# A change to a kernel

A Trainium2 kernel in raw Bass. Each change is traced through the code before it is run; then its result is given, and at the end why.

## The inputs

From the reference program:

~~~python
D_MODEL = 1024
BATCH = 1
SEQ = 1024
DEPTH = 1
DEC_BATCH = 1
DEC_SEQ = 32
PAST_LEN = 256
CHUNK = 64
Q_BLOCK = 128
SB_HEADS = 8
SB_HEAD_DIM = 64
DIFF_HEADS = 4
DIFF_HEAD_DIM = 64
SB_WIDTH = SB_HEADS * SB_HEAD_DIM
DIFF_WIDTH = DIFF_HEADS * 2 * DIFF_HEAD_DIM
MIX_WIDTH = SB_WIDTH + DIFF_WIDTH
IN_WIDTH = 3 * SB_WIDTH + 3 * DIFF_WIDTH
D_FF = 2816
RMS_EPS = 1e-6
LAMBDA_STD = 0.1
kernel_name = 'hymba_stickbreak_diffattn_macaron_step'
_drawn_inputs = setup_inputs
def setup_inputs(seed: int = 0) -> dict:
    key = jax.random.key(seed)
    ks = iter(jax.random.split(key, 40))
    f32 = jnp.float32
    def nrm(shape, scale=1.0):
        return jax.random.normal(next(ks), shape, f32) * scale
    def gain(shape):
        return 1.0 + 0.05 * nrm(shape)
    L = DEPTH
    sb_c = (L, DEC_BATCH, PAST_LEN, SB_HEADS, SB_HEAD_DIM)
    d_c = (L, DEC_BATCH, PAST_LEN, DIFF_HEADS, 2 * DIFF_HEAD_DIM)
    return {
        'x_prompt': nrm((BATCH, SEQ, D_MODEL)),
        'x_sample': nrm((DEC_BATCH, DEC_SEQ, D_MODEL)),
        'cache_sb_k': nrm(sb_c),
        'cache_sb_v': nrm(sb_c),
        'cache_diff_k': nrm(d_c),
        'cache_diff_v': nrm(d_c),
        'ff1_pre_g': gain((L, D_MODEL)),
        'ff1_w_gate': nrm((L, D_MODEL, D_FF), D_MODEL ** -0.5),
        'ff1_w_up': nrm((L, D_MODEL, D_FF), D_MODEL ** -0.5),
        'ff1_w_down': nrm((L, D_FF, D_MODEL), D_FF ** -0.5),
        'ff1_post_g': gain((L, D_MODEL)),
        'mix_pre_g': gain((L, D_MODEL)),
        'w_in': nrm((L, D_MODEL, IN_WIDTH), D_MODEL ** -0.5),
        'lam_q1': nrm((L, DIFF_HEAD_DIM), LAMBDA_STD),
        'lam_k1': nrm((L, DIFF_HEAD_DIM), LAMBDA_STD),
        'lam_q2': nrm((L, DIFF_HEAD_DIM), LAMBDA_STD),
        'lam_k2': nrm((L, DIFF_HEAD_DIM), LAMBDA_STD),
        'subln_g': gain((L, 2 * DIFF_HEAD_DIM)),
        'w_out': nrm((L, MIX_WIDTH, D_MODEL), MIX_WIDTH ** -0.5),
        'mix_post_g': gain((L, D_MODEL)),
        'ff2_pre_g': gain((L, D_MODEL)),
        'ff2_w_gate': nrm((L, D_MODEL, D_FF), D_MODEL ** -0.5),
        'ff2_w_up': nrm((L, D_MODEL, D_FF), D_MODEL ** -0.5),
        'ff2_w_down': nrm((L, D_FF, D_MODEL), D_FF ** -0.5),
        'ff2_post_g': gain((L, D_MODEL)),
        'final_g': gain((L, D_MODEL)),
    }
def setup_inputs(seed=0):
    import zlib
    import numpy as np
    out = dict(_drawn_inputs(seed))
    spreads = {}
    factors = {'lam_k1': 2.672, 'ff2_post_g': 3.592}
    for name, (base, spread) in spreads.items():
        noise = np.random.default_rng([zlib.crc32(name.encode()), seed]).standard_normal(out[name].shape)
        drawn = base * np.exp(spread * noise) if base else spread * noise
        out[name] = __import__('jax').numpy.asarray(drawn.astype(out[name].dtype))
    for name, factor in factors.items():
        out[name] = (out[name] * factor).astype(out[name].dtype)
    return out
~~~

## The kernel

This version passes the check below. Parts that the changes do not touch are left out, as marked.

~~~python
import math
from contextlib import ExitStack
import numpy as np
import concourse.bass as bass
from concourse import mybir
P = 128
D_MODEL, SEQ, DEC_SEQ, PAST = 1024, 1024, 32, 256
D_FF = 2816
HEADS_SB, HEADS_DIFF, HD = 8, 4, 64
EPS = 1e-6
LAM_INIT = 0.8 - 0.6 * math.exp(-0.3 * 0)
T = SEQ + DEC_SEQ
NT, TT = 3, T // 3
KC = D_MODEL // P
FF_ITERS = D_FF // P // 2
FF_PIECES = 6
SB_UNITS = HEADS_SB * HD // P
DIFF_UNITS = HEADS_DIFF
UNITS = SB_UNITS + DIFF_UNITS
RING = 3
# ... lines 21 to 28 left out
PIECE_IN = PIECE_FF1 + FF_PIECES * FF_ITERS
PIECE_OUT = PIECE_IN + 3 * UNITS
# ... lines 31 to 33 left out
G_SUBLN = 7 * KC
# ... lines 35 to 46 left out
def diff_tiles():
    order = list(range(1, SEQ // P, 2)) + list(range(SEQ // P - 2, -1, -2))
    tiles = []
    for i in order:
        nk = (i + 1) * P
        tiles.append(dict(q0=i * P, nq=P, k0=0, nk=nk, t0=SEQ - nk))
    tiles.append(dict(q0=SEQ, nq=DEC_SEQ, k0=SEQ, nk=KCOLS - SEQ, t0=SEQ))
# ... lines 54 to 61 left out
NBIG = sum(s["h"] is not None for s in STEPS)
# ... lines 63 to 76 left out
Q_PROMPT, K_PROMPT, Q_SAMPLE, K_SAMPLE, K_CACHE = range(NQK)
V_LOW, V_HIGH, V_SAMPLE, V_CACHE = range(NV)
TILES = diff_tiles()
NTILE = len(TILES)
# ... lines 81 to 86 stand in the diff
def v_one(t, b, n):
    return t[:, b * P:(b + n) * P]
def sample_q(t, h):
    return t[HD * h:HD * h + HD, DEC_SEQ * h:DEC_SEQ * h + DEC_SEQ]
def v_in(layout, src, n):
    return src.rearrange("p (b x d) -> p b x d", x=2, d=HD) if layout is v_pair else src
def build(nc, xT, wg1, wu1, wd1, w_mix, wg2, wu2, wd2, k_cache, v_cache, gains_d, lam_d, consts_d, dist_d,
          yT_out, kv_out):
    ctx = ExitStack()
    with ctx:
        where = [1152]
        def at(name, shape, dt, offset=None):
            size = 4 * int(np.prod(shape[1:]))
            if offset is None:
                offset = where[0]
                where[0] += -(-size // 32) * 32
# ... lines 103 to 108 stand in the diff
        wh = at("wh", [P, RING, KC, P], F32R)
        wl = at("wl", [P, RING, KC, P], F32R)
        cst = at("cst", [P, 6, P], F32)
        tri_in = where[0] - 4 * 4 * P
# ... lines 113 to 115 left out
        gains = at("gains", [P, 7 * KC + 1], F32)
# ... lines 117 to 125 left out
        ident, ones, m01, mneg = cst[:, 0, :], cst[:, 1, :], cst[:, 4, :], cst[:, 5, :]
        shared = where[0]
        resid = at("resid", [P, KC, T], F32)
        rstd = at("rstd", [P, T], F32)
        sq = at("sq", [P, 2, T], F32)
        tmp = at("tmp", [P, 2, T], F32)
# ... lines 132 to 164 left out
        psA = ctx.enter_context(nc.psum_tensor("psA", [P, 3, 512], F32))
        psB = ctx.enter_context(nc.psum_tensor("psB", [P, 3, 512], F32))
        psC = ctx.enter_context(nc.psum_tensor("psC", [P, 2, 512], F32))
# ... lines 168 to 174 left out
        def sem(name):
            return ctx.enter_context(nc.semaphore(name))
        const_in, lam_in = sem("const_in"), sem("lam_in")
        x_in = [sem(f"x_in{k}") for k in range(KC)]
        raw_in = [sem(f"raw_in{s}") for s in range(RING)]
        cache_in, dist_in, resid_in = sem("cache_in"), sem("dist_in"), sem("resid_in")
        spilled, kv_stored, y_stored = sem("spilled"), sem("kv_stored"), sem("y_stored")
        w_hi, w_ready = sem("w_hi"), sem("w_ready")
        setup_v, lam_prod, lam_sum, lam_exp, lam_half = (
            sem("setup_v"), sem("lam_prod"), sem("lam_sum"), sem("lam_exp"), sem("lam_half"))
        zeroed, y_zero = sem("zeroed"), sem("y_zero")
        sq_ready, sums, ln_done, rstd_ready = sem("sq_ready"), sem("sums"), sem("ln_done"), sem("rstd_ready")
        t_ready, xh_ready, x_ready, r_ready = sem("t_ready"), sem("xh_ready"), sem("x_ready"), sem("r_ready")
        out_sq, out_sum, out_sums, scaled_v, scaled_p = (
            sem("out_sq"), sem("out_sum"), sem("out_sums"), sem("scaled_v"), sem("scaled_p"))
        fullA, fullB, silu_done, h_done, hh_done, hl_done, y_done = (
            sem("fullA"), sem("fullB"), sem("silu_done"), sem("h_done"), sem("hh_done"), sem("hl_done"), sem("y_done"))
        proj_full, proj_out, vt_full, unit_done = (
            sem("proj_full"), sem("proj_out"), sem("vt_full"), sem("unit_done"))
        qk_hi, qk_lo, v_hi, v_lo = sem("qk_hi"), sem("qk_lo"), sem("v_hi"), sem("v_lo")
        z_full, zs_ready, u_ready, e_ready, l_ready, sp_whole, arg_whole, sp_ready, sph_ready, spl_ready = (
            sem("z_full"), sem("zs_ready"), sem("u_ready"), sem("e_ready"), sem("l_ready"), sem("sp_whole"),
            sem("arg_whole"),
            sem("sp_ready"), sem("sph_ready"), sem("spl_ready"))
        s_full, arg_ready, carried, wt_ready, wth_ready, wtl_ready, av_done, o_full, o_done = (
            sem("s_full"), sem("arg_ready"), sem("carried"), sem("wt_ready"), sem("wth_ready"), sem("wtl_ready"),
            sem("av_done"), sem("o_full"), sem("o_done"))
        dist_ready, ds_full, ds_read, nm_ready, de_done, rl_ready, c2_ready, e2_ready, dw_ready = (
            sem("dist_ready"), sem("ds_full"), sem("ds_read"), sem("nm_ready"), sem("de_done"), sem("rl_ready"),
            sem("c2_ready"), sem("e2_ready"), sem("dw_ready"))
        dt_full, dwh_ready, dwl_ready, dav_done, do_done = (
# ... lines 206 to 212 stand in the diff
            if part == V_CACHE:
# ... lines 214 to 219 stand in the diff
            return ap.rearrange("p (t c) -> p t c", t=NT)
        class Piece:
            def __init__(self, n, i=0, per=0):
                self.slot = n % RING
                self.landed = 16 * (n // RING + 1) + (16 * (per // RING)) * i
                self.count = n + 1 + per * i
        @block.sync
        def _(sp):
            def load_piece(src, piece, n_static=None):
                if n_static is None or n_static >= RING:
                    sp.wait_ge(w_ready, piece.count - RING)
                sp.dma_start(raw[:, piece.slot, :, :].rearrange("p k c -> p (k c)"), src).then_inc(raw_in[piece.slot], 16)
# ... lines 232 to 240 left out
            sp.dma_start(gains[:], gains_d).then_inc(const_in, 16)
# ... lines 242 to 251 left out
            sp.wait_ge(x_ready, 2 * KC)
# ... lines 253 to 258 left out
            def unit_dmas(unit, last=False):
# ... lines 260 to 262 left out
                for j in range(2):
                    sp.dma_start(kv_out[bass.ds(2 * unit + j, 1), :, :].rearrange("o p c -> (o p) c"),
                                 qkv[:, 1 + j, 0:T]).then_inc(kv_stored, 16)
# ... lines 266 to 278 left out
            sp.wait_ge(unit_done, 1 + DIFF_UNITS)
# ... lines 280 to 291 left out
        def split3(pe, out, wa, wb, xa, xb, start, stop, group=True):
            pe.matmul(out, wa, xa, start=start, stop=False, skip_group_check=not group)
            pe.matmul(out, wa, xb, start=False, stop=False, skip_group_check=not group)
            return pe.matmul(out, wb, xa, start=False, stop=stop, skip_group_check=not group)
        @block.tensor
        def _(pe):
            def dense(ps, piece, rh, rl_, x_base=None):
                pe.wait_ge(w_ready, piece.count)
                for k in range(KC):
                    if x_base is not None:
                        pe.wait_ge(x_ready, x_base + k + 1)
                    for wa, ra in ((wh, rh), (wh, rl_), (wl, rh)):
                        for t in range(NT):
                            last = pe.matmul(ps[:, t, 0:TT], wa[:, piece.slot, k, :], ra[:, k, t * TT:(t + 1) * TT],
                                             start=(k == 0 and wa is wh and ra is rh),
                                             stop=(k == KC - 1 and wa is wl))
                return last
# ... lines 309 to 312 left out
            def stats(norm):
                for k in range(KC):
                    pe.wait_ge(sq_ready, KC * (norm // 2) + k + 1)
                    ones_product(k % 2, k == 0, k == KC - 1).then_inc(sums, 1)
            def out_stats(norm):
# ... lines 318 to 320 left out
                pe.wait_ge(out_sq, KC * (n + 1))
                ones_product(1, False, True).then_inc(out_sums, 1)
            def ffn(base, i, n_it, x_base):
                ii = i + n_it
                piece = [Piece(base + j, i, FF_PIECES) for j in range(FF_PIECES)]
                for j in range(2):
# ... lines 327 to 330 left out
                    dense(psA, piece[2 * j], xh, xl, x_base if j == 0 else None).then_inc(fullA, 1)
# ... lines 332 to 335 left out
                    dense(psB, piece[2 * j + 1], xh, xl).then_inc(fullB, 1)
                for d in range(KC):
                    ps, full = ((psA, fullA), (psB, fullB))[d % 2]
                    if d == 0:
                        pe.wait_ge(silu_done, 6 * ii + 6)
                        pe.wait_ge(hl_done, 6 * ii + 3)
                        pe.wait_ge(w_ready, piece[5].count)
# ... lines 343 to 346 left out
                    for j in range(2):
                        for t in range(NT):
# ... lines 349 to 351 left out
                            c = slice(t * TT, (t + 1) * TT)
                            last = split3(pe, ps[:, t, 0:TT], wh[:, s, d, :], wl[:, s, d, :], hh[:, j, c], hl[:, j, c],
                                          start=j == 0, stop=j == 1)
                    last.then_inc(full, 1)
            def proj_part(unit, f, part, parts, x_base=None):
                piece = Piece(PIECE_IN + f // 3, unit, 3)
                bank = psA[:, f % 2, 0:TT]
                if part == 0:
                    if f % 3 == 0:
                        pe.wait_ge(w_ready, piece.count)
                    if f >= 2:
                        pe.wait_ge(proj_out, 9 * unit + f - 1)
                    elif f == 0 and not (isinstance(unit, int) and unit == 0):
                        pe.wait_ge(proj_out, 9 * unit)
                todo = [(k, n) for k in range(KC) for n in range(3)]
                for k, n in todo[part * len(todo) // parts:(part + 1) * len(todo) // parts]:
                    if x_base is not None and f == 0 and n == 0:
                        pe.wait_ge(x_ready, x_base + k + 1)
                    wa, xa = ((wh, xh), (wh, xl), (wl, xh))[n]
                    last = pe.matmul(bank, wa[:, piece.slot, k, :], xa[:, k, (f % 3) * TT:(f % 3 + 1) * TT],
# ... lines 372 to 377 stand in the diff
                last.then_inc(vt_full, 1)
            def sb_unit(unit, mode):
                def scores(unit, n):
                    s = STEPS[n]
                    if n >= 2:
                        pe.wait_ge(zs_ready, NSTEP * unit + n - 1)
                    elif n == 0 and mode != FIRST:
# ... lines 385 to 387 left out
                    elif n == NBIG:
                        pe.wait_ge(qk_lo, NQK * unit + K_CACHE + 1)
                    kc = slice(s["kb"] * P, (s["kb"] + 1) * P)
                    out = Z[n % 2][:, 0:s["w"]]
                    if s["h"] is None:
                        last = split3(pe, out, kh[:, kc], kl[:, kc], qsh[:], qsl[:], start=True, stop=True)
                    else:
                        r = slice(HD * s["h"], HD * s["h"] + HD)
                        qc = slice(s["c0"], s["c0"] + s["w"])
                        last = split3(pe, out, kh[r, kc], kl[r, kc], qh[r, qc], ql[r, qc], start=True, stop=True)
# ... lines 398 to 410 left out
                def values(unit, n):
                    s = STEPS[n]
                    pe.wait_ge(wtl_ready, NSTEP * unit + n + 1)
                    if s["first"] and s["h"] != 1:
                        pe.wait_ge(v_lo, NV * unit + (V_LOW, V_HIGH, V_CACHE)[s["g"]] + 1)
                        if s["g"] > 0:
                            pe.wait_ge(o_done, 3 * unit + s["g"])
                        elif mode != FIRST:
                            pe.wait_ge(o_done, 3 * unit)
# ... lines 420 to 448 left out
            def diff_unit(unit, head, filler):
                def scores(t):
# ... lines 451 to 454 left out
                    for m in range(2):
                        if t["i"] >= 1:
                            pe.wait_ge(ds_read, 2 * NTILE * head + 2 * (t["i"] - 1) + m + 1)
# ... lines 458 to 464 left out
                def turn(t, g, gn):
                    if g == 0:
                        pe.wait_ge(dw_ready, NTILE * head + t["i"] + 1)
# ... lines 468 to 471 left out
                    for x, b in enumerate(t["groups"][g]):
                        last = pe.transpose(DT[:, x * P:(x + 1) * P], maps[:, t["i"] % 2, 0, b * P:(b + 1) * P], ident)
                    last.then_inc(dt_full, 1)
                def values(t, g, gn):
# ... lines 476 to 478 left out
                    if g == 0 and t["i"] >= 2:
                        pe.wait_ge(do_done, NTILE * head + t["i"] - 1)
                    out = DO[:, (t["i"] % 2) * P:(t["i"] % 2) * P + t["nq"]]
                    for x, b in enumerate(t["groups"][g]):
                        kb = t["k0"] // P + b
                        vc, wc = slice(kb * P, (kb + 1) * P), slice(x * P, x * P + t["nq"])
# ... lines 485 to 490 stand in the diff
                        scores(TILES[tick])
                    if tick == 0:
                        pe.wait_ge(proj_out, 9 * unit + 9)
                        turn_values(VT, unit, 0, 4)
                        turn_values(DT, unit, 4, 4)
                        turn_values(DVT, unit, SEQ // P, 1)
# ... lines 497 to 511 stand in the diff
                pe.drain().then_inc(unit_done, 1)
            pe.wait_ge(const_in, 32)
            stats(0)
# ... lines 515 to 519 left out
            pe.matmul(psC[:, 0, 0:2], ones[0:HD, :], lamp[:], start=True, stop=True).then_inc(lam_sum, 1)
            stats(2)
            for f in range(9):
                proj_part(0, f, 0, 1, KC)
            sb_unit(0, FIRST)
            with pe.Fori(1, SB_UNITS) as i:
                sb_unit(i, MIDDLE)
            sb_unit(SB_UNITS, TAIL)
            pe.drain().then_inc(unit_done, 1)
            pe.wait_ge(o_done, 3 * SB_UNITS)
# ... lines 530 to 548 stand in the diff
            with pe.Fori(0, FF_ITERS) as i:
                ffn(PIECE_FF2, i, FF_ITERS, 3 * KC)
            pe.wait_ge(y_done, 8 * 2 * FF_ITERS + 7)
            out_stats(5)
            stats(6)
        @block.scalar
        def _(act):
            def split_hi(piece):
                act.wait_ge(raw_in[piece.slot], piece.landed)
                act.activation(wh[:, piece.slot, :, :], raw[:, piece.slot, :, :], ACT.Copy).then_inc(w_hi, 1)
            def root(norm):
                act.activation(tiles3(rstd[:]), bank3(psA), ACT.Ln, scale=1.0 / D_MODEL, bias=EPS).then_inc(ln_done, 1)
                act.wait_ge(ln_done, norm + 1)
                act.activation(rstd[:], rstd[:], ACT.Exp, scale=-0.5).then_inc(rstd_ready, 1)
            def square(norm, k):
                if norm > 0 or k >= 2:
                    act.wait_ge(sums, KC * (norm // 2) + k - 1)
                act.activation(sq[:, k % 2, :], resid[:, k, :], ACT.Square).then_inc(sq_ready, 1)
            def stats(norm, r_base):
                for k in range(KC):
                    act.wait_ge(r_ready, r_base + k + 1)
# ... lines 570 to 579 stand in the diff
            def ffn_norm(norm):
                act.preload_act_table_set("natural_log_exp_and_others")
                for k in range(KC):
                    act.wait_ge(y_done, 8 * (norm // 4 + 1) * FF_ITERS + k + 1)
                    out_square(norm, k)
            def x_hi(t_base):
                for k in range(KC):
                    act.wait_ge(t_ready, t_base + k + 1)
                    act.activation(xh[:, k, :], tmp[:, k % 2, :], ACT.Copy).then_inc(xh_ready, 1)
            def ffn(base, i, n_it, last=False, late=True):
                ii = i + n_it
                piece = [Piece(base + j, i, FF_PIECES) for j in range(2 * FF_PIECES)]
                def silu(j):
                    act.wait_ge(fullA, 6 * ii + j + 1)
                    for t in range(NT):
                        c = slice(t * TT, (t + 1) * TT)
                        act.activation(tmp[:, j, c], psA[:, t, 0:TT], ACT.Silu).then_inc(silu_done, 1)
                def hidden_hi(j):
                    for t in range(NT):
                        c = slice(t * TT, (t + 1) * TT)
                        act.wait_ge(h_done, 6 * ii + 3 * j + t + 1)
                        act.activation(hh[:, j, c], tmp[:, j, c], ACT.Copy).then_inc(hh_done, 1)
# ... lines 602 to 633 left out
            act.activation(lame[:], psC[:, 0, 0:2], ACT.Exp).then_inc(lam_exp, 1)
            x_hi(T_SPLIT_MIX)
            def proj_evac(unit, f):
                act.wait_ge(proj_full, 9 * unit + f + 1)
                act.activation(qkv[:, f // 3, (f % 3) * TT:(f % 3 + 1) * TT], psA[:, f % 2, 0:TT], ACT.Copy,
                               scale=HD ** -0.5 if f < 3 else 1.0).then_inc(proj_out, 1)
# ... lines 640 to 676 left out
            def sb_unit(unit, mode):
                def sp_hi(unit, n):
# ... lines 679 to 684 left out
                    act.activation(sph_of(n), u_of(n), ACT.Copy).then_inc(sph_ready, 1)
                def weight_exp(unit, n):
                    act.wait_ge(arg_ready, NSTEP * unit + n + 1)
                    act.activation(zs_of(n), zs_of(n), ACT.Exp).then_inc(wt_ready, 1)
                def soft_exp(unit, n):
                    act.wait_ge(u_ready, NSTEP * unit + n + 1)
                    act.activation(u_of(n), u_of(n), ACT.Exp).then_inc(e_ready, 1)
                def weight_hi(unit, n):
# ... lines 693 to 697 left out
                    act.activation(wth_of(n), zs_of(n), ACT.Copy).then_inc(wth_ready, 1)
                def soft_ln(unit, n):
                    act.wait_ge(e_ready, NSTEP * unit + n + 1)
                    act.activation(u_of(n), u_of(n), ACT.Ln, bias=1.0).then_inc(l_ready, 1)
                for tick in ticks(mode):
# ... lines 703 to 709 left out
                    if tick == 1:
                        split_hi(Piece(PIECE_IN + 5, unit, 3))
                        v_high(unit, V_LOW, v_pair, VT)
                    elif tick == 2:
                        qk_high(unit, Q_SAMPLE)
                    elif tick == 3:
                        v_high(unit, V_HIGH, v_pair, VT)
                    elif tick == 4:
                        qk_high(unit, K_SAMPLE)
                    elif tick == 5:
                        v_high(unit, V_SAMPLE, v_pair, VT)
                    elif tick == 7:
                        v_high(unit, V_CACHE, v_pair)
                    elif tick == 8:
                        qk_high(unit, K_CACHE)
                    if tick and tick % 3 == 0:
                        next_evac(unit, tick // 3 - 1)
                    if tick and tick % 9 == 0:
                        split_hi(Piece(PIECE_IN + 3 + tick // 9 - 1, unit + 1, 3))
                    if tick == NBIG:
# ... lines 730 to 735 stand in the diff
                    act.wait_ge(nm_ready, NTILE * head + t["i"] + 1)
                    for m in range(2):
                        act.activation(maps[:, s, m, 0:t["nk"]], maps[:, s, m, 0:t["nk"]], ACT.Exp, bias=nm[:, s, m:m + 1],
                                       accum_out=ls[:, s, m:m + 1]).then_inc(de_done, 1)
                def turned_hi(t, g, gn):
# ... lines 741 to 744 left out
                    act.activation(dwh[:, gn % 2, 0:w], DT[:, 0:w], ACT.Copy).then_inc(dwh_ready, 1)
                gn = 0
                for tick in range(NTILE + 1):
# ... lines 748 to 753 left out
                    elif tick == NTILE and filler:
                        act.wait_ge(ds_full, 2 * NTILE * head + 2 * NTILE)
# ... lines 756 to 761 left out
                    if tick < NTILE:
# ... lines 763 to 766 left out
                    if tick == 0:
                        split_hi(Piece(PIECE_IN + 5, unit, 3))
                        qk_high(unit, Q_SAMPLE, pair=False)
                    elif tick == 1:
                        qk_high(unit, K_SAMPLE)
                        v_high(unit, V_CACHE, v_one)
                        qk_high(unit, K_CACHE)
                    if filler and 0 < tick < NTILE:
# ... lines 775 to 780 stand in the diff
                    act.wait_ge(zeroed, 5)
                proj_evac(0, f)
                if f % 3 == 2:
                    split_hi(Piece(PIECE_IN + 3 + f // 3))
# ... lines 785 to 787 left out
            with act.Fori(1, SB_UNITS) as i:
                sb_unit(i, MIDDLE)
            sb_unit(SB_UNITS, TAIL)
            with act.Fori(0, DIFF_UNITS - 1) as i:
# ... lines 792 to 820 stand in the diff
            act.preload_act_table_set("silu_and_others")
            with act.Fori(0, FF_ITERS - 1) as i:
                ffn(PIECE_FF2, i, FF_ITERS)
            ffn(PIECE_FF2, FF_ITERS - 1, FF_ITERS, last=True)
# ... lines 825 to 828 left out
        def _(dve):
            dve.sem_inc(y_done, 8)
            def split_lo(piece):
                dve.wait_ge(w_hi, piece.count)
                dve.tensor_tensor(wl[:, piece.slot, :, :], raw[:, piece.slot, :, :], wh[:, piece.slot, :, :].bitcast(F32),
                                  ALU.subtract).then_inc(w_ready, 1)
            def x_split(norm, g, x_base):
                dve.wait_ge(rstd_ready, norm + 1)
                def scaled(k):
                    if k >= 2:
                        dve.wait_ge(x_ready, x_base + k - 1)
                    dve.scalar_tensor_tensor(tmp[:, k % 2, :], resid[:, k, :], gains[:, KC * g + k:KC * g + k + 1],
                                             rstd[:], ALU.mult, ALU.mult).then_inc(t_ready, 1)
                def low(k):
                    dve.wait_ge(xh_ready, x_base + k + 1)
                    dve.tensor_tensor(xl[:, k, :], tmp[:, k % 2, :], xh[:, k, :].bitcast(F32), ALU.subtract).then_inc(x_ready, 1)
# ... lines 845 to 849 left out
            def square_sum(norm, k):
                n = norm // 2
                dve.wait_ge(out_sq, KC * n + k + 1)
                if k >= 2:
                    dve.wait_ge(out_sum, (KC - 2) * n + k - 1)
                dve.tensor_tensor(sq[:, 0, :], sq[:, 0, :], sq[:, 1, :], ALU.add).then_inc(out_sum, 1)
            def post(norm, g):
                n = norm // 2
                dve.wait_ge(rstd_ready, norm + 1)
                def add(k):
# ... lines 860 to 863 left out
                    dve.scalar_tensor_tensor(resid[:, k, :], y[:, k, :], gains[:, KC * g + k:KC * g + k + 1],
                                             resid[:, k, :], ALU.mult, ALU.add).then_inc(r_ready, 1)
                for k in range(KC):
                    if k < POST_DVE:
                        dve.tensor_tensor(y[:, k, :], y[:, k, :], rstd[:], ALU.mult).then_inc(scaled_v, 1)
# ... lines 869 to 871 left out
            def ffn(base, i, n_it, last=False, norm=None):
                ii = i + n_it
                piece = [Piece(base + j, i, FF_PIECES) for j in range(2 * FF_PIECES)]
                def hidden(j):
                    dve.wait_ge(fullB, 6 * ii + j + 1)
                    for t in range(NT):
                        c = slice(t * TT, (t + 1) * TT)
                        dve.wait_ge(silu_done, 6 * ii + 3 * j + t + 1)
                        dve.tensor_tensor(tmp[:, j, c], psB[:, t, 0:TT], tmp[:, j, c], ALU.mult).then_inc(h_done, 1)
# ... lines 881 to 891 left out
                for d in range(KC):
                    ps, full = ((psA, fullA), (psB, fullB))[d % 2]
# ... lines 894 to 947 left out
            def sb_unit(unit, mode):
# ... lines 949 to 972 left out
                    masked(unit, n, dve.tensor_tensor(zs_of(n), zs_of(n), S[s["bank"]][:, s["off"]:s["off"] + s["w"]],
                                                      ALU.subtract), zs_of(n), mneg, ALU.min, arg_whole, arg_ready)
                def sp_lo(unit, n):
                    dve.wait_ge(sph_ready, NSTEP * unit + n + 1)
                    dve.tensor_tensor(spl_of(n), u_of(n), sph_of(n).bitcast(F32), ALU.subtract).then_inc(spl_ready, 1)
                def weight_lo(unit, n):
                    dve.wait_ge(wth_ready, NSTEP * unit + n + 1)
                    dve.tensor_tensor(wtl_of(n), zs_of(n), wth_of(n).bitcast(F32), ALU.subtract).then_inc(wtl_ready, 1)
                def output(unit, n):
                    s = STEPS[n]
                    if s["last"] and s["h"] != 0:
                        dve.wait_ge(av_done, NSTEP * unit + n + 1)
                        w = 512 if s["h"] is not None else DEC_SEQ
                        dve.tensor_copy(y[:, bass.ds(unit, 1), s["g"] * 512:s["g"] * 512 + w],
                                        O[:, 0:w].rearrange("p (o c) -> p o c", o=1)).then_inc(o_done, 1)
                for tick in ticks(mode):
# ... lines 989 to 991 left out
                    if mode != TAIL:
                        if tick == 2:
                            v_low(unit, V_LOW, v_pair, VT)
                            split_lo(Piece(PIECE_IN + 5, unit, 3))
                        elif tick == 3:
                            qk_low(unit, Q_SAMPLE)
                        elif tick == 4:
                            v_low(unit, V_HIGH, v_pair, VT)
                        elif tick == 5:
                            qk_low(unit, K_SAMPLE)
                        elif tick == 6:
                            v_low(unit, V_SAMPLE, v_pair, VT)
                        elif tick == 8:
                            v_low(unit, V_CACHE, v_pair)
                        elif tick == 9:
                            qk_low(unit, K_CACHE)
                        elif tick == NBIG:
                            qk_low(unit + 1, Q_PROMPT)
                        elif tick == NBIG + 1:
                            qk_low(unit + 1, K_PROMPT)
                        if tick > 9 and tick % 9 == 1:
# ... lines 1013 to 1018 stand in the diff
                dve.tensor_scalar(dist[:], dist[:], 0.25, None, ALU.mult).then_inc(dist_ready, 1)
                dve.wait_ge(dist_ready, head + 1)
                def biased(t):
                    s = t["i"] % 2
                    if t["i"] >= 2:
                        dve.wait_ge(dw_ready, NTILE * head + t["i"] - 1)
                    for m in range(2):
                        dve.wait_ge(ds_full, 2 * NTILE * head + 2 * t["i"] + m + 1)
                        dve.sem_inc(held, 1)
                        dve.tensor_tensor_reduce(maps[:, s, m, 0:t["nk"]],
                                                 DS[m].rearrange("p a b -> p (a b)")[:, 0:t["nk"]],
                                                 dist[:, t["t0"]:t["t0"] + t["nk"]], 1.0, -3.0e38, ALU.add, ALU.max,
                                                 mx[:, s, m:m + 1]).then_inc(ds_read, 1)
                    dve.wait_ge(ds_read, 2 * NTILE * head + 2 * t["i"] + 2)
                    dve.tensor_scalar(nm[:, s, :], mx[:, s, :], -1.0, None, ALU.mult).then_inc(nm_ready, 1)
                def turned_lo(t, g, gn):
                    w = P * len(t["groups"][g])
                    dve.wait_ge(dwh_ready, NGRP * head + gn + 1)
                    dve.tensor_tensor(dwl[:, gn % 2, 0:w], DT[:, 0:w], dwh[:, gn % 2, 0:w].bitcast(F32),
                                      ALU.subtract).then_inc(dwl_ready, 1)
                def weights(t):
                    s, i = t["i"] % 2, t["i"]
                    dve.wait_ge(de_done, 2 * NTILE * head + 2 * i + 2)
                    dve.reciprocal(rl[:, s, :], ls[:, s, :]).then_inc(rl_ready, 1)
                    dve.wait_ge(rl_ready, NTILE * head + i + 1)
                    dve.tensor_tensor(c2[:, s, :], rl[:, s, 1:2], neglam[:], ALU.mult).then_inc(c2_ready, 1)
                    dve.wait_ge(c2_ready, NTILE * head + i + 1)
                    dve.tensor_scalar(maps[:, s, 1, 0:t["nk"]], maps[:, s, 1, 0:t["nk"]], c2[:, s, :], None,
                                      ALU.mult).then_inc(e2_ready, 1)
                    dve.wait_ge(e2_ready, NTILE * head + i + 1)
                    dve.scalar_tensor_tensor(maps[:, s, 0, 0:t["nk"]], maps[:, s, 0, 0:t["nk"]], rl[:, s, 0:1],
                                             maps[:, s, 1, 0:t["nk"]], ALU.mult, ALU.add).then_inc(dw_ready, 1)
                def output(t, gn):
# ... lines 1052 to 1054 left out
                    dve.tensor_copy(y[:, bass.ds(unit, 1), t["q0"]:t["q0"] + t["nq"]],
                                    DO[:, (t["i"] % 2) * P:(t["i"] % 2) * P + t["nq"]].rearrange("p (o c) -> p o c", o=1)
                                    ).then_inc(do_done, 1)
                gn = 0
                for tick in range(NTILE + 2):
# ... lines 1060 to 1064 left out
                    if tick < NTILE:
# ... lines 1066 to 1070 left out
                    if 1 <= tick <= NTILE:
# ... lines 1072 to 1075 left out
                    if tick < NTILE:
                        weights(TILES[tick])
                    if tick == 0:
                        split_lo(Piece(PIECE_IN + 5, unit, 3))
                        qk_low(unit, Q_SAMPLE, pair=False)
                    elif tick == 1:
                        qk_low(unit, K_SAMPLE)
                        v_low(unit, V_CACHE, v_one)
# ... lines 1084 to 1089 stand in the diff
                qk_low(0, j)
            sb_unit(0, FIRST)
            with dve.Fori(1, SB_UNITS) as i:
                sb_unit(i, MIDDLE)
            sb_unit(SB_UNITS, TAIL)
# ... lines 1095 to 1118 stand in the diff
            with dve.Fori(0, FF_ITERS - 1) as i:
                ffn(PIECE_FF2, i, FF_ITERS)
            ffn(PIECE_FF2, FF_ITERS - 1, FF_ITERS, last=True, norm=5)
            post(5, G_FF2_POST)
            dve.wait_ge(rstd_ready, 7)
            for k in range(KC):
                dve.scalar_tensor_tensor(y[:, k, :], resid[:, k, :], gains[:, KC * G_FINAL + k:KC * G_FINAL + k + 1],
                                         rstd[:], ALU.mult, ALU.mult).then_inc(t_ready, 1)
        @block.gpsimd
        def _(pool):
            pool.memset(y[:], 0.0).then_inc(y_zero, 1)
            def post(norm):
                pool.wait_ge(rstd_ready, norm + 1)
                for k in range(POST_DVE, KC):
                    pool.tensor_tensor(y[:, k, :], y[:, k, :], rstd[:], ALU.mult).then_inc(scaled_p, 1)
            post(1)
            pool.wait_ge(spilled, 16 * KC)
            pool.memset(qkv[:, :, T:TP], 0.0).then_inc(zeroed, 1)
# ... lines 1137 to 1156 left out
    before = k < q
# ... lines 1158 to 1215 left out
~~~

## The check

Each version is built for the chip and then run in the instruction-level simulator with its race detector on. The run must end, and the outputs must be finite and agree with the reference within bounds. A version can fail by a data race, a semaphore race, a deadlock, NaN or inf, wrong values, a read of memory that it has not written, or a refusal by the build. The simulator fills memory that was never written with NaN and refuses most reads of bytes that still belong to an earlier tile.

## Change 1, to the kernel above

~~~diff
--- before.py
+++ after.py
@@ -81,6 +81,10 @@
 NGRP = sum(len(t["groups"]) for t in TILES)
 T_SPLIT_FF1, T_SPLIT_MIX, T_SUB = 0, KC, 2 * KC
 T_SPLIT_FF2, T_FINAL = T_SUB + DIFF_UNITS, T_SUB + DIFF_UNITS + KC
+EARLY = 2
+EARLY_TICK = 5
+OUT_ORDER = [0, EARLY, 1] + list(range(EARLY + 1, KC))
+SUB_TILES = NT * (DIFF_UNITS - 1)
 POST_DVE = 4
 def v_pair(t, b, n):
     return t.rearrange("p (b x d) -> p b x d", x=3, d=HD)[:, b:b + n, 0:3:2, :]
@@ -103,6 +107,7 @@
             return nc.alloc_sbuf_tensor_at(name, shape, dt, offset=offset)
         xh = at("xh", [P, KC, T], F32R)
         xl = at("xl", [P, KC, T], F32R)
+        roots, squares = (at(n, [P, DIFF_UNITS, T], F32, 1152 + 4 * T * (SB_UNITS + c)) for n, c in (("roots", 0), ("squares", KC)))
         y_at = where[0]
         y = at("y", [P, KC, T], F32)
         raw = at("raw", [P, RING, KC, P], F32)
@@ -206,7 +211,8 @@
             sem("dt_full"), sem("dwh_ready"), sem("dwl_ready"), sem("dav_done"), sem("do_done"))
         sub_sq, sub_sum, sub_ln, sub_rstd, sub_t = (
             sem("sub_sq"), sem("sub_sum"), sem("sub_ln"), sem("sub_rstd"), sem("sub_t"))
-        wo_full, wo_out = sem("wo_full"), sem("wo_out")
+        early_full, early_out, wo_full, wo_out = (
+            sem("early_full"), sem("early_out"), sem("wo_full"), sem("wo_out"))
         held = sem("held")
         block = ctx.enter_context(nc.Block())
         def v_part(part, bank):
@@ -214,6 +220,14 @@
                 return SEQ // P + 1, 2, kvc[:, 1, :]
             n = 1 if part == V_SAMPLE else 4
             return 4 * part, n, bank[:, 0:n * P]
+        def sub_squares(e):
+            return squares[:, e, :]
+        def sub_rstd_of(e):
+            return roots[:, e, :]
+        def sub_bank(m):
+            return psA[:, m % 2, 0:TT] if m < SUB_TILES else (psC[:, 0, 0:TT], psC[:, 1, 0:TT], psA[:, 2, 0:TT])[m - SUB_TILES]
+        def tile(t):
+            return slice(t * TT, (t + 1) * TT)
         def bank3(ps):
             return ps[:, :, 0:TT]
         def tiles3(ap):
@@ -372,6 +386,39 @@
                                      start=(k, n) == todo[0], stop=(k, n) == todo[-1])
                 if part == parts - 1:
                     last.then_inc(proj_full, 1)
+            def sub_sums(e):
+                pe.wait_ge(sub_sq, e + 1)
+                for t in range(NT):
+                    m = NT * e + t
+                    if 2 <= m < SUB_TILES:
+                        pe.wait_ge(sub_ln, m - 1)
+                    pe.matmul(sub_bank(m), ones, sub_squares(e)[:, tile(t)], start=True, stop=True).then_inc(sub_sum, 1)
+            def early_bank(w):
+                return psA[:, (SUB_TILES + w) % 2, 0:TT]
+            def out_products(bank, d, t, chunks, start, stop):
+                slot = Piece(PIECE_OUT + d).slot
+                for k in chunks:
+                    for n, (wa, xa) in enumerate(((wh, xh), (wh, xl), (wl, xh))):
+                        last = pe.matmul(bank, wa[:, slot, k, :], xa[:, k, tile(t)],
+                                         start=start and (k, n) == (0, 0), stop=stop and (k, n) == (chunks[-1], 2))
+                return last
+            def last_head(bank, d, t):
+                return split3(pe, bank, wh[:, Piece(PIECE_OUT + d).slot, KC - 1, :], wl[:, Piece(PIECE_OUT + d).slot, KC - 1, :],
+                              xh[:, KC - 1, tile(t)], xl[:, KC - 1, tile(t)], True, True)
+            def out_part(w, part, parts):
+                if part == 0:
+                    if w == 0:
+                        pe.wait_ge(x_ready, 3 * KC - 1)
+                    pe.wait_ge(w_ready, Piece(PIECE_OUT + w // NT).count)
+                    if w < 2:
+                        pe.wait_ge(sub_ln, SUB_TILES + w - 1)
+                    else:
+                        pe.wait_ge(early_out, w - 1)
+                n = KC - 1
+                last = out_products(early_bank(w), w // NT, w % NT, range(part * n // parts, (part + 1) * n // parts),
+                                    part == 0, part == parts - 1)
+                if part == parts - 1:
+                    last.then_inc(early_full, 1)
             def turn_values(bank, unit, b0, n):
                 for b in range(n):
                     last = pe.transpose(bank[:, b * P:(b + 1) * P], qkv[:, 2, (b0 + b) * P:(b0 + b + 1) * P], ident)
@@ -485,6 +532,14 @@
                         last = split3(pe, out, vh[:, vc], vl[:, vc], dwh[:, gn % 2, wc], dwl[:, gn % 2, wc],
                                       start=g == 0 and x == 0, stop=b == t["groups"][-1][-1])
                     last.then_inc(dav_done, 1)
+                def fill(tick, half):
+                    if filler:
+                        if tick < NTILE:
+                            proj_part(unit + 1, tick, half, 2)
+                    elif half == 0 and 0 < tick < DIFF_UNITS:
+                        sub_sums(tick - 1)
+                    elif tick >= EARLY_TICK:
+                        out_part(tick - EARLY_TICK, half, 2)
                 gn = 0
                 for tick in range(NTILE + 1):
                     if tick < NTILE:
@@ -497,15 +552,13 @@
                     t = TILES[tick - 1] if tick else None
                     if t:
                         turn(t, 0, gn)
-                    if filler and tick < NTILE:
-                        proj_part(unit + 1, tick, 0, 2)
+                    fill(tick, 0)
                     if t:
                         values(t, 0, gn)
                         gn += 1
                         if len(t["groups"]) > 1:
                             turn(t, 1, gn)
-                    if filler and tick < NTILE:
-                        proj_part(unit + 1, tick, 1, 2)
+                    fill(tick, 1)
                     if t and len(t["groups"]) > 1:
                         values(t, 1, gn)
                         gn += 1
@@ -530,19 +583,30 @@
             with pe.Fori(0, DIFF_UNITS - 1) as i:
                 diff_unit(i + SB_UNITS, i, True)
             diff_unit(UNITS - 1, DIFF_UNITS - 1, False)
-            for d in range(DIFF_UNITS):
-                pe.wait_ge(sub_sq, d + 1)
-                if d >= 2:
-                    pe.wait_ge(sub_ln, d - 1)
-                ps = (psA, psB)[d % 2]
-                for t in range(NT):
-                    last = pe.matmul(ps[:, t, 0:TT], ones, sq[:, d % 2, t * TT:(t + 1) * TT], start=True, stop=True)
-                last.then_inc(sub_sum, 1)
+            for w in range(NTILE + 1 - EARLY_TICK, NT * EARLY):
+                out_part(w, 0, 1)
+            for t in range(NT):
+                if t == 0:
+                    pe.wait_ge(w_ready, Piece(PIECE_OUT + EARLY).count)
+                    pe.wait_ge(do_done, NTILE * DIFF_UNITS)
+                elif t == 1:
+                    sub_sums(DIFF_UNITS - 1)
+                out_products(psB[:, t, 0:TT], EARLY, t, range(KC - 1), True, False)
             pe.wait_ge(x_ready, 3 * KC)
-            for d in range(KC):
-                if d >= 2:
-                    pe.wait_ge(wo_out, d - 1)
-                dense((psA, psB)[d % 2], Piece(PIECE_OUT + d), xh, xl).then_inc(wo_full, 1)
+            for n, d in enumerate(OUT_ORDER):
+                ps = (psA, psB)[n % 2]
+                if n == 0:
+                    pe.wait_ge(early_out, NT * EARLY)
+                    pe.wait_ge(sub_ln, NT * DIFF_UNITS)
+                elif n >= 2:
+                    pe.wait_ge(wo_out, n - 1)
+                if d <= EARLY:
+                    for t in range(NT):
+                        last = out_products(ps[:, t, 0:TT], d, t, [KC - 1], False, True) if d == EARLY else \
+                            last_head(ps[:, t, 0:TT], d, t)
+                    last.then_inc(wo_full, 1)
+                else:
+                    dense(ps, Piece(PIECE_OUT + d), xh, xl).then_inc(wo_full, 1)
             pe.wait_ge(wo_out, KC - 1)
             out_stats(3)
             stats(4)
@@ -570,10 +634,10 @@
                     square(norm, k)
                 act.wait_ge(sums, KC * (norm // 2 + 1))
                 root(norm)
-            def out_square(norm, k):
+            def out_square(norm, k, chunk=None):
                 if k >= 2:
                     act.wait_ge(out_sum, (KC - 2) * (norm // 2) + k - 1)
-                act.activation(sq[:, min(k, 1), :], y[:, k, :], ACT.Square).then_inc(out_sq, 1)
+                act.activation(sq[:, min(k, 1), :], y[:, k if chunk is None else chunk, :], ACT.Square).then_inc(out_sq, 1)
             def out_root(norm):
                 act.wait_ge(out_sums, norm // 2 + 1)
                 root(norm)
@@ -730,6 +794,23 @@
                         act.wait_ge(z_full, NSTEP * unit + NBIG)
                         qk_high(unit + 1, Q_PROMPT)
                         qk_high(unit + 1, K_PROMPT)
+            def sub_square(e):
+                act.activation(sub_squares(e), y[:, SB_UNITS + e, :], ACT.Square).then_inc(sub_sq, 1)
+            def sub_root(e):
+                for t in range(NT):
+                    act.wait_ge(sub_sum, NT * e + t + 1)
+                    act.activation(sub_rstd_of(e)[:, tile(t)], sub_bank(NT * e + t), ACT.Ln, scale=1.0 / P,
+                                   bias=EPS).then_inc(sub_ln, 1)
+                act.wait_ge(sub_ln, NT * e + NT)
+                act.activation(sub_rstd_of(e), sub_rstd_of(e), ACT.Exp, scale=-0.5).then_inc(sub_rstd, 1)
+            def out_hi(d):
+                act.activation(xh[:, d, :], y[:, d, :], ACT.Copy).then_inc(xh_ready, 1)
+            def sub_hi(e):
+                act.wait_ge(t_ready, T_SUB + e + 1)
+                act.activation(xh[:, SB_UNITS + e, :], y[:, SB_UNITS + e, :], ACT.Copy).then_inc(xh_ready, 1)
+            def early_evac(w):
+                act.wait_ge(early_full, w + 1)
+                act.activation(y[:, w // NT, tile(w % NT)], psA[:, (SUB_TILES + w) % 2, 0:TT], ACT.Copy).then_inc(early_out, 1)
             def diff_unit(unit, head, filler):
                 def exps(t):
                     s = t["i"] % 2
@@ -775,6 +856,21 @@
                         next_evac(unit, tick - 1)
                         if tick % 3 == 0:
                             split_hi(Piece(PIECE_IN + 3 + tick // 3 - 1, unit + 1, 3))
+                    if not filler:
+                        if tick == 0:
+                            act.wait_ge(do_done, NTILE * (DIFF_UNITS - 1))
+                            act.wait_ge(o_done, 3 * SB_UNITS)
+                            for e in range(DIFF_UNITS - 1):
+                                sub_square(e)
+                        elif tick < DIFF_UNITS:
+                            sub_root(tick - 1)
+                        if tick < 2:
+                            out_hi(2 * tick)
+                            out_hi(2 * tick + 1)
+                        if 2 <= tick <= DIFF_UNITS:
+                            sub_hi(tick - 2)
+                        if tick > EARLY_TICK:
+                            early_evac(tick - EARLY_TICK - 1)
             for f in range(8):
                 if f == 2:
                     act.wait_ge(spilled, 16 * KC)
@@ -792,29 +888,17 @@
                 diff_unit(i + SB_UNITS, i, True)
             diff_unit(UNITS - 1, DIFF_UNITS - 1, False)
             act.wait_ge(do_done, NTILE * DIFF_UNITS)
+            sub_square(DIFF_UNITS - 1)
+            for w in range(NTILE - EARLY_TICK, NT * EARLY):
+                early_evac(w)
+            sub_root(DIFF_UNITS - 1)
+            sub_hi(DIFF_UNITS - 1)
             act.wait_ge(kv_stored, 32 * UNITS)
-            def sub_square(e):
-                act.activation(sq[:, e % 2, :], y[:, SB_UNITS + e, :], ACT.Square).then_inc(sub_sq, 1)
-            sub_square(0)
-            sub_square(1)
-            for d in range(SB_UNITS):
-                act.activation(xh[:, d, :], y[:, d, :], ACT.Copy).then_inc(xh_ready, 1)
-            for e in range(DIFF_UNITS):
-                act.wait_ge(sub_sum, e + 1)
-                if e >= 1:
-                    act.wait_ge(t_ready, T_SUB + e)
-                act.activation(tiles3(rstd[:]), bank3((psA, psB)[e % 2]), ACT.Ln, scale=1.0 / P, bias=EPS).then_inc(sub_ln, 1)
-                if e + 2 < DIFF_UNITS:
-                    sub_square(e + 2)
-                act.wait_ge(sub_ln, e + 1)
-                act.activation(rstd[:], rstd[:], ACT.Exp, scale=-0.5).then_inc(sub_rstd, 1)
-                act.wait_ge(t_ready, T_SUB + e + 1)
-                act.activation(xh[:, SB_UNITS + e, :], tmp[:, e % 2, :], ACT.Copy).then_inc(xh_ready, 1)
-            for d in range(KC):
-                act.wait_ge(wo_full, d + 1)
-                split_hi(Piece(PIECE_OUT + 3 + d))
-                act.wait_ge(wo_out, d + 1)
-                out_square(3, d)
+            for n, d in enumerate(OUT_ORDER):
+                act.wait_ge(wo_full, max(n, OUT_ORDER.index(n)) + 1)
+                split_hi(Piece(PIECE_OUT + 3 + n))
+                act.wait_ge(wo_out, n + 1)
+                out_square(3, n, d)
             out_root(3)
             stats(4, KC)
             x_hi(T_SPLIT_FF2)
@@ -1013,6 +1097,14 @@
                             split_lo(Piece(PIECE_IN + 3 + tick // 9 - 1, unit + 1, 3))
                     for a in stage(unit, mode, tick, 5):
                         output(*a)
+            def sub_scale(e):
+                d = SB_UNITS + e
+                dve.wait_ge(sub_rstd, e + 1)
+                dve.scalar_tensor_tensor(y[:, d, :], y[:, d, :], gains[:, G_SUBLN:G_SUBLN + 1], sub_rstd_of(e),
+                                         ALU.mult, ALU.mult).then_inc(t_ready, 1)
+            def out_lo(d):
+                dve.wait_ge(xh_ready, 2 * KC + d + 1)
+                dve.tensor_tensor(xl[:, d, :], y[:, d, :], xh[:, d, :].bitcast(F32), ALU.subtract).then_inc(x_ready, 1)
             def diff_unit(unit, head, filler):
                 dve.wait_ge(dist_in, 16)
                 dve.wait_ge(qk_lo, NQK * unit + K_PROMPT + 1)
@@ -1084,6 +1176,14 @@
                         qk_low(unit, K_CACHE)
                     if filler and 0 < tick < NTILE and tick % 3 == 0:
                         split_lo(Piece(PIECE_IN + 3 + tick // 3 - 1, unit + 1, 3))
+                    if not filler:
+                        if tick < 2:
+                            out_lo(2 * tick)
+                            out_lo(2 * tick + 1)
+                        if 1 <= tick < DIFF_UNITS:
+                            sub_scale(tick - 1)
+                        if 2 <= tick <= DIFF_UNITS:
+                            out_lo(SB_UNITS + tick - 2)
             dve.wait_ge(lam_half, 1)
             for j in range(2):
                 split_lo(Piece(PIECE_IN + 3 + j))
@@ -1095,24 +1195,18 @@
             with dve.Fori(0, DIFF_UNITS - 1) as i:
                 diff_unit(i + SB_UNITS, i, True)
             diff_unit(UNITS - 1, DIFF_UNITS - 1, False)
-            for d in range(SB_UNITS):
-                dve.wait_ge(xh_ready, 2 * KC + d + 1)
-                dve.tensor_tensor(xl[:, d, :], y[:, d, :], xh[:, d, :].bitcast(F32), ALU.subtract).then_inc(x_ready, 1)
-            for e in range(DIFF_UNITS):
-                d = SB_UNITS + e
-                dve.wait_ge(sub_rstd, e + 1)
-                if e >= 2:
-                    dve.wait_ge(x_ready, 2 * KC + d - 1)
-                dve.scalar_tensor_tensor(tmp[:, e % 2, :], y[:, d, :], gains[:, G_SUBLN:G_SUBLN + 1], rstd[:],
-                                         ALU.mult, ALU.mult).then_inc(t_ready, 1)
-                dve.wait_ge(xh_ready, 2 * KC + d + 1)
-                dve.tensor_tensor(xl[:, d, :], tmp[:, e % 2, :], xh[:, d, :].bitcast(F32), ALU.subtract).then_inc(x_ready, 1)
-            for d in range(KC):
-                dve.wait_ge(wo_full, d + 1)
-                dve.tensor_copy(tiles3(y[:, d, :]), bank3((psA, psB)[d % 2])).then_inc(wo_out, 1)
-                split_lo(Piece(PIECE_OUT + 3 + d))
-                if d >= 2:
-                    square_sum(3, d - 1)
+            sub_scale(DIFF_UNITS - 1)
+            out_lo(KC - 1)
+            for n, d in enumerate(OUT_ORDER):
+                dve.wait_ge(wo_full, n + 1)
+                if d < EARLY:
+                    dve.wait_ge(early_out, NT * EARLY)
+                    dve.tensor_tensor(tiles3(y[:, d, :]), bank3((psA, psB)[n % 2]), tiles3(y[:, d, :]), ALU.add).then_inc(wo_out, 1)
+                else:
+                    dve.tensor_copy(tiles3(y[:, d, :]), bank3((psA, psB)[n % 2])).then_inc(wo_out, 1)
+                split_lo(Piece(PIECE_OUT + 3 + n))
+                if n >= 2:
+                    square_sum(3, n - 1)
             dve.wait_ge(resid_in, 16 * KC)
             post(3, G_MIX_POST)
             x_split(4, G_FF2_PRE, 3 * KC)
~~~

### Trace

1. The hunks in order.
 - Constants `EARLY = 2`, `EARLY_TICK = 5`, `OUT_ORDER = [0,2,1,3,4,5,6,7]`, `SUB_TILES = 9`.
 - `roots` and `squares` are placed at fixed offsets over `xh`/`xl`.
 - New semaphores `early_full`, `early_out`; helpers `sub_bank` (psA 0/1, then psC 0, psC 1, psA 2) and `tile`.
 - PE: `sub_sums`, `out_products`, `last_head`, `out_part`, and `fill` inside `diff_unit`; the tail after the last unit is rewritten.
 - ACT: `out_square` takes a chunk; `sub_square`, `sub_root`, `out_hi`, `sub_hi`, `early_evac` join the last unit's ticks; the tail is rewritten.
 - DVE: `sub_scale`, `out_lo` in the last unit; the tail is rewritten.

2. Placement. T = 1056, so one chunk is 4224 bytes. `roots` starts at 1152 + 4·T·4, which is `xh` chunk 4; `squares` starts at 1152 + 4·T·12, which is `xl` chunk 4 (`xl` starts at 1152 + 33792). Each spans four chunks and ends with its host. Does `sub_hi(e)` overwrite a root still being read? It waits `t_ready` T_SUB+e+1, incremented by `sub_scale(e)`, the only reader. Does `out_lo(4+e)` overwrite squares PE still reads? It waits `xh_ready` from `sub_hi(e)`, which follows ACT's wait on `sub_sum`. Both are ordered.

3. First write of that region. `sub_square(0..2)` at tick 0 of unit 7 writes `xl` 4..6, last read by unit 7's projection. ACT evacuated that projection behind `proj_full`, and PE's wait for `proj_out` 9·7+9 = 72 at tick 0 requires all nine evacuations. The data read, `y` 4..6, is covered by `do_done` 27 and y 0..3 by `o_done` 12. All of those increments come from earlier units. No race here.

4. Weight slots. With three units in the ring, unit 6 splits PIECE_OUT+0 and +1, and unit 7 tick 0 splits PIECE_OUT+2, so d = 0, 1, 2 are resident. In the tail, ACT at n=1 splits PIECE_OUT+4 into d=1's slot and waits `max(1, 2)+1` = 3, the third `wo_full`, which is d=1. At n=2 it waits 3, past d=2. PE's third entry needs only `wo_out` 1. DVE at n=1 copies and increments before `split_lo` blocks. The order closes.

5. Output banks. `w=0` uses psA bank 1 (9 % 2) and waits `sub_ln` 8, the read of m=7 in that bank; `w=1` uses bank 0 and waits 9. `w=2` at PE tick 7 waits `early_out` 1, given by ACT tick 6. PE ticks 5..9 cover w=0..4, the tail w=5; ACT ticks 6..9 cover w=0..3, the tail 4 and 5. `early_evac` overwrites y 0 and 1 only after `x_ready` 23, past every `out_lo` of them. psB starts after `do_done` 36. The final psA use waits `early_out` 6 and `sub_ln` 12. Counts agree.

6. The removed `sq`/`tmp`/`rstd` use. `kv_stored` now comes after the sub-norm work, but in SBUF that work writes only `xh`, `xl`, `y`. The first write of `sq` is `out_square(3, 0, 0)`, behind the wait. DVE's `square_sum` follows `out_sq`. Closed.

7. `sub_sums` inside the ticks, by numbers.
 - Tick 1: m=0, 1 free; m=2 waits `sub_ln` 1.
 - Tick 2: m=3, 4, 5 wait `sub_ln` 2, 3, 4.
 - Tick 3: m=6, 7, 8 wait `sub_ln` 5, 6, 7.
 `sub_root(e)` gives `sub_ln` 3e+1..3e+3 in ACT's tick e+1. Thus `sub_ln` 6 is the end of ACT tick 2, and `sub_ln` 7 is the first increment of `sub_root(2)`, in ACT tick 3. The third product of each tick therefore needs ACT to reach the end of that same tick while PE stands inside `fill(tick, 0)`.

8. Which work must ACT complete before `sub_root` in that tick? The added `if not filler:` block stands last in the ACT tick body, after exps, turns and splits. PE in a tick issues `scores`, `turn(t, 0)`, `fill(tick, 0)`, `values(t, 0)`, `turn(t, 1)`. For ticks 1 and 2, t is block row 1 (nk = 256, two blocks) and row 3 (nk = 512, four blocks). Those fit one 512-column bank, so one group: PE has already issued everything ACT's turned half needs. No hang at these ticks.

9. Tick 3: `TILES[2]` comes from `range(1, 8, 2)`, i=5, nk = 768, six blocks. `DT` takes `P` columns per block; the Trainium skill's PSUM page gives 512 fp32 per bank, and the two-group branch exists, so six blocks form two groups. PE does `turn(t, 0)`, then `sub_sums(2)`; m=6 and m=7 pass and m=8 waits `sub_ln` 7. `turn(t, 1)`, the producer of group 1's `dt_full`, stands behind it on the same queue.

10. ACT at tick 3: `turned_hi` of group 0 passes. If group 1's `turned_hi` is in the same tick, it waits for a `dt_full` that PE has not issued, and `sub_root(2)` stands behind it. PE waits for `sub_ln` 7, ACT for `dt_full`: a cycle on two in-order queues. DVE cannot break it, since `turned_lo` of group 1 waits `dwh_ready` from ACT.

11. Could ACT handle group 1 a tick later? The calls of `turned_hi` are in left-out lines before the added block, so the order is not shown directly. Its loop has `range(NTILE + 1)` trips, the same count as PE's, whose tick handles both groups of `TILES[tick - 1]`; that matches a same-tick call. The projection filler avoided this coupling: `next_evac(unit, tick - 1)` evacuates the previous tick's product, so PE never waited for the same tick's end. `sub_root(tick - 1)` has no such lag relative to `sub_sums(tick - 1)`.

12. Weighing. Aliases, slots, the reordered output loop and early banks all close. The open point is m=8 at tick 3, with `sub_ln` 7 behind ACT's second group; if that group is converted in its own tick, the stop happens on every schedule. The forecast is a deadlock, with the left-out call order as the reservation.

Verdict before the run: it deadlocks (chance of passing: 40 in 100).

### Result

The version deadlocked.

~~~text
DeadlockException: Deadlock detected!
simulate(): machine quiescent with 26 timeline(s) still parked — deadlock:
  core 0 I-3388: parked on SemWait { wait: SyncWait { sync_type: semaphore, id: 191, ant_name: Some("sub_ln"), wait_mode: sem_ge_imm, wait_value: Some(7), wait_reg: None }, receive_overhead_ns: 29 }
  core 0 I-355: parked on SemWait { wait: SyncWait { sync_type: semaphore, id: 151, ant_name: Some("unit_done"), wait_mode: sem_ge_imm, wait_value: Some(5), wait_reg: None }, receive_overhead_ns: 0 }
  core 0 I-6235: parked on SemWait { wait: SyncWait { sync_type: semaphore, id: 184, ant_name: Some("dt_full"), wait_mode: sem_ge_imm, wait_value: Some(43), wait_reg: None }, receive_overhead_ns: 4 }
  core 0 I-8322: parked on SemWait { wait: SyncWait { sync_type: semaphore, id: 185, ant_name: Some("dwh_ready"), wait_mode: sem_ge_imm, wait_value: Some(43), wait_reg: None }, receive_overhead_ns: 7 }
[cut]
~~~

## Trying a fix

Steps 9 and 10 found this. Groups per tile (1, 1, 2, 2, 2, 2, 1, 1, 1) make `NGRP` 13, so `dt_full` 43 = 39 + 4 is tile 2's second group; `sub_ln` 7 is m=8's wait. `sub_sums` must follow `turn(t, 1, gn)`, which half 1 of `fill` does.

~~~diff
--- before.py
+++ after.py
@@ -537,5 +537,5 @@
                         if tick < NTILE:
                             proj_part(unit + 1, tick, half, 2)
-                    elif half == 0 and 0 < tick < DIFF_UNITS:
+                    elif half == 1 and 0 < tick < DIFF_UNITS:
                         sub_sums(tick - 1)
                     elif tick >= EARLY_TICK:
~~~

At tick 3 the tensor queue now issues `turn(t, 1, gn)` before it can wait for `sub_ln` 7, so the scalar queue can convert the second group and reach `sub_root(2)`. Ticks 1 and 2 only place the sums after `values(t, 0, gn)`. No count changes, and `out_part` starts at tick 5. The remaining risks are a left-out wait in the scalar tick that needs `values(t, 1, gn)`, and a race in the aliased or early buffers that the stop hid. Chance of passing: 85 in 100.

The patched version passed the check.

The pass confirms that the cycle is gone, and the check found no second fault behind it; the patched version was not run on a chip. The patch cures the fault. "`sub_sums` must follow" is too strong: m = 6 and m = 7 wait only for the previous tick's `sub_ln`, so m = 8 alone must follow. The patch gives up running every in-tick sum before `values(t, 0, gn)`. The group counts rest on left-out lines, a likely reading.

## Why change 1 failed

The deciding rule comes from the code and the Trainium skill's PSUM page: matmuls start in program order and ScalarE's queue is strict FIFO, so a wait holds up everything behind it. Before the change, the last unit's ticks had no filler on PE, and the sub-norm products stood after the whole unit, behind every `turn`. A chip would hang too.

The trace in hindsight. Steps 7, 9 and 10 decided it, and they hold.

Step 2 is false in "the only reader": the in-place `ACT.Exp` in `sub_root` also reads `sub_rstd_of(e)`, so there are two readers. `sub_scale` waits for its `sub_rstd`, so the ordering claim holds. Step 4 says "three units in the ring", but `RING = 3` counts pieces, and one unit takes three of them; the residency of d = 0, 1, 2 still holds.

Steps 10 and 11 rested on left-out ACT lines for the place of `turned_hi`. The parked `dt_full` wait settles that doubt: ACT handles the second group before `sub_root(2)` in the same tick. The trace named no second fault, and the patched version showed none.

To carry over. When work is inserted into an in-order queue, take each of its waits and find where the incrementing instruction stands on its own engine's queue. If it stands behind a wait for something that the first queue issues only after the inserted work, as the second `turn` was here, the two queues block each other.
